# Transformer layer: three attention forms, gated merge, layer norms, squared-ReLU MLP

A Trainium2 kernel in Tile, and a series of changes to it. Each change is traced through the code, then its result is given.

The kernel builds a list of `items`, each a matmul group `mm` into one `mm` bank and an evacuation `ev` that runs one loop turn later. The fp32 operands of the projections are split into a high and a low `F32R` part, so such a product takes three matmuls; weight chunks arrive by `nc.sync` DMA in `raw` and are split into `wh` and `wl` by `pump`. Attention heads are Python generators that `step` advances between items, using six `at` banks. Most intermediates share 43 slots of tag `s`, while the transposed input and later the normalized activations use tags `XH` and `XL` with one slot each. Tile orders all engines by data dependence and by slot release.

## The inputs

The reference program's inputs, by name, type and shape:

~~~text
x: float32 [1, 512, 1024]
p: float32 [1, 1, 512, 256]
w_in: float32 [1, 1024, 10752]
da_lambda: float32 [1, 4, 64]
da_norm: float32 [1, 128]
w_branch_da: float32 [1, 512, 1024]
w_branch_sb: float32 [1, 512, 1024]
w_branch_dil: float32 [1, 512, 1024]
w_out: float32 [1, 1024, 1024]
ln1_g: float32 [1, 1024]
ln1_b: float32 [1, 1024]
w_up: float32 [1, 1024, 4096]
w_down: float32 [1, 4096, 1024]
w_ple_gate: float32 [1, 1024, 1024]
w_ple: float32 [1, 256, 1024]
ln2_g: float32 [1, 1024]
ln2_b: float32 [1, 1024]
rel_bias: float32 [32, 16]
~~~

## The kernel

This version passes the check below. Parts that the changes do not touch are left out, as marked.

~~~python
import math
from collections import deque
from contextlib import ExitStack
import numpy as np
import concourse.bass as bass
from concourse import mybir
from concourse.masks import make_identity
F32 = mybir.dt.float32
F32R = mybir.dt.float32r
BF16 = mybir.dt.bfloat16
AF = mybir.ActivationFunctionType
OP = mybir.AluOpType
S = 512
D = 1024
P = 128
FF = 4096
ALPHA = 2.0 ** 0.25
EPS = 1e-5
LAM_INIT = 0.8 - 0.6 * math.exp(0.0)
NEG = -1.0e30
REL_BUCKETS = 32
REL_MAX_DIST = 2048
OFF = {}
# ... lines 24 to 45 left out
def trunk(tc, a, out):
    nc = tc.nc
    es = ExitStack()
    with es:
        big = es.enter_context(tc.tile_pool(name="big", bufs=64))
        ring = es.enter_context(tc.tile_pool(name="ring", bufs=1))
        one = es.enter_context(tc.tile_pool(name="one", bufs=1))
        psum = es.enter_context(tc.tile_pool(name="psum", bufs=1, space=bass.MemoryType.PSUM))
        dram = es.enter_context(tc.tile_pool(name="dram", bufs=1, space=bass.MemoryType.DRAM))
        nc.scalar.preload_act_table_set("natural_log_exp_and_others")
        NSLOT = 43
        uid = [0]
        def nm(s):
            uid[0] += 1
            return f"{s}_{uid[0]}"
        def slot(name, dt=F32):
            return big.tile([P, 512], dt, name=nm(name), tag="s", bufs=NSLOT)
        def small(name, n):
            return one.tile([P, n], F32, name=nm(name), tag=f"sm{n}", bufs=12)
        def mm_bank():
            return psum.tile([P, 512], F32, name=nm("mm"), tag="mm", bufs=2)
        def at_bank():
            return psum.tile([P, 512], F32, name=nm("at"), tag="at", bufs=6)
        def mm3(ps, wh, wl, xh, xl, start, stop):
            nc.tensor.matmul(ps, wh, xh, start=start, stop=False, skip_group_check=True)
            nc.tensor.matmul(ps, wh, xl, start=False, stop=False, skip_group_check=True)
            nc.tensor.matmul(ps, wl, xh, start=False, stop=stop, skip_group_check=True)
        flip = [0]
        def cp(o, i):
            flip[0] ^= 1
            if flip[0]:
                nc.scalar.copy(o, i)
            else:
                nc.vector.tensor_copy(o, i)
        def split_psum(ps, name, scale=1.0):
            h = slot(name + "h", F32R)
            lo = slot(name + "l", F32R)
            nc.scalar.activation(h, ps, AF.Copy, scale=scale)
            nc.vector.scalar_tensor_tensor(lo, ps, scale, h.bitcast(F32), op0=OP.mult, op1=OP.subtract)
            return h, lo
        def sub_hi(o, ps, sc, hi):
            nc.vector.scalar_tensor_tensor(o, ps, sc, hi.bitcast(F32), op0=OP.mult, op1=OP.subtract)
        A, B = slice(0, 64), slice(64, 128)
        def evac_stacked(ps, name, sc):
            ta, tb = slot(name + "a", F32R), slot(name + "b", F32R)
            nc.scalar.activation(ta[A], ps[A], AF.Copy, scale=sc)
            nc.scalar.activation(tb[B], ps[B], AF.Copy, scale=sc)
            sub_hi(ta[B], ps[A], sc, ta[A])
            sub_hi(tb[A], ps[B], sc, tb[B])
            return ta, tb
        def evac_twice(ps, name, sc):
            ta, tb, lo = slot(name + "a", F32R), slot(name + "b", F32R), slot(name + "l", F32R)
            nc.scalar.activation(ta[A], ps[A], AF.Copy, scale=sc)
            nc.scalar.activation(tb[B], ps[B], AF.Copy, scale=sc)
            sub_hi(lo[A], ps[A], sc, ta[A])
            sub_hi(lo[B], ps[B], sc, tb[B])
            nc.vector.tensor_copy(ta[B], ta[A].bitcast(F32))
            nc.vector.tensor_copy(tb[A], tb[B].bitcast(F32))
            return ta, tb, lo
        def mm_pair(ps, st, tw, side, cs, cm, start, stop):
            rs = (A, B)[side]
            nc.tensor.matmul(ps, st[side][:, cs], tw[side][:, cm], start=start, stop=False, skip_group_check=True)
            nc.tensor.matmul(ps, st[side][rs, cs], tw[2][rs, cm], start=False, stop=stop, skip_group_check=True)
        RING, RAW = 8, 3
        chunks = []
        st = {"dma": 0, "split": 0, "freed": 0}
        def chunk(src, w):
            c = {"src": src, "w": w}
            chunks.append(c)
            return c
        def issue_dma():
            c = chunks[st["dma"]]
            r = ring.tile([P, 1024], F32, name=nm("raw"), tag="raw", bufs=RAW)
            c["raw"] = r[:, :c["w"]]
            nc.sync.dma_start(c["raw"], c["src"])
            st["dma"] += 1
        def issue_split():
            c = chunks[st["split"]]
            w = c["w"]
            if c.get("dst") is None:
                h = ring.tile([P, 1024], F32R, name=nm("wh"), tag="wh", bufs=RING)
                lo = ring.tile([P, 1024], F32R, name=nm("wl"), tag="wl", bufs=RING)
                parts = [(h[:, :w], lo[:, :w], 0, w)]
                c["h"], c["l"] = parts[0][:2]
            else:
                parts = c["dst"]
            for h, lo, a0, a1 in parts:
                raw = c["raw"][:, a0:a1]
                nc.scalar.copy(h, raw)
                nc.vector.tensor_sub(lo, raw, h.bitcast(F32))
            st["split"] += 1
        def pump(limit, most=2):
            n = 0
            while n < most and st["split"] < len(chunks) and st["split"] < limit + RING:
                while st["dma"] < len(chunks) and st["dma"] < st["split"] + RAW:
                    issue_dma()
                issue_split()
                n += 1
            while st["dma"] < len(chunks) and st["dma"] < st["split"] + RAW:
                issue_dma()
        items = []
        def item(cs, mm, ev, n=24, need=None):
            items.append({"c": cs, "mm": mm, "ev": ev, "need": need})
        xhT = one.tile([P, 8, 512], F32R, name="xhT", tag="XH", bufs=1)
        xlT = one.tile([P, 8, 512], F32R, name="xlT", tag="XL", bufs=1)
        xh = [xhT[:, k, :] for k in range(8)]
        xl = [xlT[:, k, :] for k in range(8)]
        xt = a["xT"]
        for i in range(4):
            c = chunk(xt[:, 2 * i:2 * i + 2, :].rearrange("p k t -> p (k t)"), 1024)
            c["x"] = i
        T = {}
        V = {}
        gate_raw = {}
        scale = {"da_q": 0.125, "sb_q": 0.125, "dl_q": 128.0 ** -0.5}
        def t_item(nt, name, j):
            c = chunk(a["wt"][nt].rearrange("p k m -> p (k m)"), 1024)
            def mm(ps):
                for k in range(8):
                    s = slice(k * P, k * P + P)
                    mm3(ps, c["h"][:, s], c["l"][:, s], xh[k], xl[k], k == 0, k == 7)
            def ev(ps):
                sc = scale.get(name, 1.0)
                if name in ("sb_k", "da_q"):
                    T[name, j] = evac_stacked(ps, name, sc)
                elif name in ("sb_q", "da_k"):
                    T[name, j] = evac_twice(ps, name, sc)
                elif name == "gate":
                    t = slot("graw")
                    cp(t, ps)
                    gate_raw[j] = t
                else:
                    t = slot(name)
                    if j < 4:
                        o, i = t, ps
                    else:
                        o = t.rearrange("p (c n) -> p c n", c=4)
                        i = ps.rearrange("p (n c) -> p c n", c=4)
                    if name == "dl_q":
                        nc.scalar.activation(o, i, AF.Copy, scale=sc)
                    else:
                        nc.vector.tensor_copy(o, i)
                    T[name, j] = t
            item([c], mm, ev)
        def v_items(nv, name, g):
            cs = [chunk(a["wv"][nv, c].rearrange("p k n -> p (k n)"), 1024) for c in range(4)]
            for tt in range(4):
                def mm(ps, tt=tt):
                    for k in range(8):
                        c = cs[k // 2]
                        s = slice((k % 2) * 512, (k % 2) * 512 + 512)
                        if name == "dl_v" and g > 0:
                            x1, x2 = xh[k][:, tt::4], xl[k][:, tt::4]
                        else:
                            x1, x2 = xh[k][:, tt * P:tt * P + P], xl[k][:, tt * P:tt * P + P]
                        nc.tensor.matmul(ps, x1, c["h"][:, s], start=k == 0, stop=False)
                        nc.tensor.matmul(ps, x1, c["l"][:, s], start=False, stop=False)
                        nc.tensor.matmul(ps, x2, c["h"][:, s], start=False, stop=k == 7)
                def ev(ps, tt=tt):
                    if name == "sb_v":
                        v = [slot(name, F32R).rearrange("p (h two d) -> p h two d", two=2, d=64) for _ in range(2)]
                        pv = ps.rearrange("p (h d) -> p h d", d=64)
                        for i in range(2):
                            hs = slice(4 * i, 4 * i + 4)
                            nc.scalar.copy(v[i][:, :, 0, :], pv[:, hs, :])
                            nc.vector.tensor_sub(v[i][:, :, 1, :], pv[:, hs, :], v[i][:, :, 0, :].bitcast(F32))
                        V[name, g, tt] = v
                    else:
                        t = slot(name)
                        cp(t, ps)
                        V[name, g, tt] = t
                item(cs if tt == 3 else [], mm, ev, need=cs)
        nt = nv = 0
        order = main_order()
        for kind, name, j in order:
# ... lines 221 to 232 left out
        def gate_sig(i, j):
            t = gate_raw.pop(8 * i + j)
            nc.scalar.activation(t, t, AF.Sigmoid)
            sg[i, j] = t
        def branch_items(j):
            c1 = chunk(a["wb1"][j].rearrange("p k m -> p (k m)"), 1024)
            c2 = chunk(a["wb2"][j].rearrange("p k m -> p (k m)"), 512)
            for i in range(3):
                def mm(ps, i=i):
                    c = c2 if i == 2 else c1
                    for k in range(4):
                        s = slice(((i % 2) * 4 + k) * P, ((i % 2) * 4 + k) * P + P)
                        h, lo = oTs[4 * i + k]
                        mm3(ps, c["h"][:, s], c["l"][:, s], h, lo, k == 0, k == 3)
                def ev(ps, i=i):
                    gate_sig(i, j)
                    g = sg.pop((i, j))
                    nc.vector.tensor_mul(g, g, ps)
                    if i == 0:
                        merged[j] = g
                    else:
                        nc.vector.tensor_add(merged[j], merged[j], g)
                    if i == 2:
                        m = merged[j]
                        h = slot("mh", F32R)
                        lo = slot("ml", F32R)
                        nc.scalar.copy(h, m)
                        nc.vector.tensor_sub(lo, m, h.bitcast(F32))
                        merged[j] = (h, lo)
                item([c1, c2] if i == 2 else [], mm, ev, need=[c1, c2])
        first_branch = [None]
        LEAD = 2
        gates = [(j, i) for j in range(8) for i in range(3)]
        for j in range(LEAD):
            for i in range(3):
                t_item(nt, "gate", 8 * i + j)
                nt += 1
        first_branch[0] = len(items)
        for j in range(8):
            branch_items(j)
            if j + LEAD < 8:
                for i in range(3):
                    t_item(nt, "gate", 8 * i + j + LEAD)
                    nt += 1
        x1 = {}
        x1T = {}
        x1Tl = {}
        acc = {}
        lnc = {}
        def ln_consts(g, b):
            for n in (g, b):
                t = [slot(n) for _ in range(2)]
                for h in range(2):
                    src = a[n]
                    nc.gpsimd.dma_start(t[h], bass.AP(tensor=src.tensor, offset=src.offset + 512 * h,
                                                      ap=[[0, P], [1, 512]]))
                lnc[n] = t
        def layer_norm(ts, g, b, fin):
            s6 = one.tile([P, 2, 6], F32, name=nm("bn6"), tag="bn6", bufs=3)
            for h in range(2):
                nc.vector.bn_stats(s6[:, h, :], ts[h])
            mv = small("mv", 2)
            nc.vector.bn_aggr(mv, s6)
            r = small("lr", 2)
            nc.vector.tensor_scalar(r[:, 0:1], mv[:, 1:2], EPS, None, op0=OP.add)
            nc.gpsimd.tensor_tensor(r[:, 0:1], r[:, 0:1], mhalf, OP.pow)
            nc.vector.scalar_tensor_tensor(r[:, 1:2], mv[:, 0:1], -1.0, r[:, 0:1], op0=OP.mult, op1=OP.mult)
            for h in range(2):
                nc.scalar.activation(ts[h], ts[h], AF.Identity, bias=r[:, 1:2], scale=r[:, 0:1])
                nc.vector.tensor_mul(ts[h], ts[h], lnc[g][h])
                nc.vector.tensor_add(ts[h], ts[h], lnc[b][h])
                fin(h, ts[h])
        xn = {}
        def load_xn(tt):
            for h in range(2):
                t = slot("xn")
                nc.gpsimd.dma_start(t, a["xn"][:, tt, 512 * h:512 * h + 512])
                xn[tt, h] = t
        ln1_done = {}
        def wout_items():
            for half in range(2):
                cs = [chunk(a["wo"][half, c].rearrange("p k n -> p (k n)"), 1024) for c in range(4)]
                for tt in range(4):
                    def mm(ps, tt=tt, cs=cs):
                        for k in range(8):
                            c = cs[k // 2]
                            s = slice((k % 2) * 512, (k % 2) * 512 + 512)
                            h, lo = merged[k]
                            q = slice(tt * P, tt * P + P)
                            nc.tensor.matmul(ps, h[:, q], c["h"][:, s], start=k == 0, stop=False)
                            nc.tensor.matmul(ps, h[:, q], c["l"][:, s], start=False, stop=False)
                            nc.tensor.matmul(ps, lo[:, q], c["h"][:, s], start=False, stop=k == 7)
                    def ev(ps, tt=tt, half=half):
                        y = xn.pop((tt, half))
                        nc.vector.scalar_tensor_tensor(y, y, ALPHA, ps, op0=OP.mult, op1=OP.add)
                        x1[tt, half] = y
                        if half:
                            pending.append(ln1_gen(tt))
                    item(cs if tt == 3 else [], mm, ev, need=cs)
        def ln1_gen(tt):
            def fin(h, t):
                pass
# ... lines 335 to 337 left out
            if not x1T:
                bh = one.tile([P, 8, 512], F32R, name="x1hT", tag="XH", bufs=1)
                bl = one.tile([P, 8, 512], F32R, name="x1lT", tag="XL", bufs=1)
# ... lines 341 to 354 left out
        def ple_items():
            cs = [chunk(a["wp"][half].rearrange("p k n -> p (k n)"), 1024) for half in range(2)]
            for half in range(2):
                for tt in range(4):
                    def mm(ps, tt=tt, half=half):
                        c = cs[half]
                        for k in range(2):
                            s = slice(k * 512, k * 512 + 512)
                            q = slice(tt * P, tt * P + P)
                            h, lo = pTs[k]
                            nc.tensor.matmul(ps, h[:, q], c["h"][:, s], start=k == 0, stop=False)
                            nc.tensor.matmul(ps, h[:, q], c["l"][:, s], start=False, stop=False)
                            nc.tensor.matmul(ps, lo[:, q], c["h"][:, s], start=False, stop=k == 1)
                    def ev(ps, tt=tt, half=half):
                        t = slot("ple")
                        cp(t, ps)
                        ple[tt, half] = t
                    item([cs[half]] if tt == 3 else [], mm, ev, need=cs)
        def pleg_items():
            for half in range(2):
                cs = [chunk(a["wg"][half, c].rearrange("p k n -> p (k n)"), 1024) for c in range(4)]
                for tt in range(4):
                    def mm(ps, tt=tt, cs=cs):
                        for k in range(8):
                            c = cs[k // 2]
                            s = slice((k % 2) * 512, (k % 2) * 512 + 512)
                            q = slice(tt * P, tt * P + P)
                            nc.tensor.matmul(ps, x1T[k][:, q], c["h"][:, s], start=k == 0, stop=False)
                            nc.tensor.matmul(ps, x1T[k][:, q], c["l"][:, s], start=False, stop=False)
                            nc.tensor.matmul(ps, x1Tl[k][:, q], c["h"][:, s], start=False, stop=k == 7)
                    def ev(ps, tt=tt, half=half):
                        g = slot("sg2")
                        nc.scalar.activation(g, ps, AF.Sigmoid)
                        nc.vector.tensor_mul(g, g, ple.pop((tt, half)))
                        t = x1[tt, half]
                        nc.vector.scalar_tensor_tensor(t, t, ALPHA, g, op0=OP.mult, op1=OP.add)
                        acc[tt, half] = t
                    item(cs if tt == 3 else [], mm, ev, need=cs)
        hid = {}
        NB = 4
        def mlp_items():
            def up(f):
                c = chunk(a["wu"][f].rearrange("p k m -> p (k m)"), 1024)
                def mm(ps):
                    for k in range(8):
                        s = slice(k * P, k * P + P)
                        mm3(ps, c["h"][:, s], c["l"][:, s], x1T[k], x1Tl[k], k == 0, k == 7)
                def ev(ps):
                    t = slot("hid")
                    nc.scalar.activation(t, ps, AF.Relu)
                    nc.vector.tensor_mul(t, t, t)
                    h = slot("hh", F32R)
                    lo = slot("hl", F32R)
                    nc.scalar.copy(h, t)
                    nc.vector.tensor_sub(lo, t, h.bitcast(F32))
                    hid[f] = (h, lo)
                item([c], mm, ev)
            def down(b):
                cs = [chunk(a["wd"][b * NB + f], 1024) for f in range(NB)]
                for tt in range(4):
                    for half in range(2):
                        def mm(ps, tt=tt, half=half):
                            q = slice(tt * P, tt * P + P)
                            s = slice(half * 512, half * 512 + 512)
                            for f in range(NB):
                                h, lo = hid[b * NB + f]
                                c = cs[f]
                                nc.tensor.matmul(ps, h[:, q], c["h"][:, s], start=f == 0, stop=False)
                                nc.tensor.matmul(ps, h[:, q], c["l"][:, s], start=False, stop=False)
                                nc.tensor.matmul(ps, lo[:, q], c["h"][:, s], start=False, stop=f == NB - 1)
                        def ev(ps, tt=tt, half=half):
                            t = acc[tt, half]
                            nc.vector.tensor_add(t, t, ps)
                            if b == FF // P // NB - 1 and half:
                                def fin(h, y):
                                    (nc.sync if h else nc.scalar).dma_start(
                                        out[0, tt * P:tt * P + P, 512 * h:512 * h + 512], y)
                                layer_norm([acc[tt, 0], acc[tt, 1]], "ln2_g", "ln2_b", fin)
                        item(cs if (tt, half) == (3, 1) else [], mm, ev, need=cs)
            nb = FF // P // NB
            for f in range(NB):
                up(f)
            for b in range(nb):
                if b + 1 < nb:
                    for f in range(NB):
                        up((b + 1) * NB + f)
                down(b)
        wout_at = len(items)
        ple_items()
        wout_items()
        pleg_items()
        mlp_items()
        for i in range(4):
            while st["dma"] < min(len(chunks), st["split"] + RAW):
                issue_dma()
            chunks[i]["dst"] = [(xh[2 * i + j], xl[2 * i + j], 512 * j, 512 * j + 512) for j in range(2)]
            issue_split()
        pump(4, 2)
        ident = one.tile([P, P], F32, name="ident")
        make_identity(nc, ident)
        identb = one.tile([P, P], BF16, name="identb")
        nc.vector.tensor_copy(identb, ident)
        mhalf = one.tile([P, 1], F32, name="mhalf")
        nc.vector.memset(mhalf, -0.5)
        ones_f = one.tile([P, P], F32, name="ones_f")
        nc.gpsimd.memset(ones_f, -1.0)
        ones_r = one.tile([P, P], F32R, name="ones_r")
        nc.vector.tensor_copy(ones_r, ones_f)
        tri_f = one.tile([P, P], F32, name="tri_f")
        nc.gpsimd.affine_select(tri_f, ones_f, pattern=[[-1, P]], compare_op=OP.is_ge, fill=0.0,
                                base=0, channel_multiplier=1)
        tri_r = one.tile([P, P], F32R, name="tri_r")
        nc.vector.tensor_copy(tri_r, tri_f)
        mask_f = one.tile([P, 2, P], F32, name="mask_f")
        nc.gpsimd.memset(mask_f, NEG)
        nc.gpsimd.affine_select(mask_f[:, 1, :], mask_f[:, 1, :], pattern=[[-1, P]], compare_op=OP.is_ge,
                                fill=0.0, base=0, channel_multiplier=1)
        mask_b = one.tile([P, 2, P], BF16, name="mask_b")
        nc.vector.tensor_copy(mask_b, mask_f)
        rel = one.tile([33, 16], F32, name="rel")
        nc.vector.memset(rel, NEG)
        nc.gpsimd.dma_start(rel[0:32, :], a["rel"])
        oh = [slot("oh") for _ in range(3)]
        ohd = a["onehot"]
        nc.gpsimd.dma_start(oh[0][:33, :], ohd[:, 0:512])
        nc.gpsimd.dma_start(oh[1][:33, :], ohd[:, 512:1024])
        nc.gpsimd.dma_start(oh[2][:33, :], ohd[:, 1024:1536])
        rv = dram.tile([16, 640], F32, name="rv")
        def rel_vec(cols, segs):
            for src, d0, n in segs:
                ps = at_bank()
                nc.tensor.matmul(ps[0:4, :n], rel[:, cols], src, start=True, stop=True)
                sb = one.tile([4, 512], F32, name=nm("rvs"), tag="rvs", bufs=2)
                nc.scalar.copy(sb[:, :n], ps[0:4, :n])
                nc.gpsimd.dma_start(rv[cols, d0:d0 + n], sb[:, :n])
        rel_vec(slice(0, 4), [(oh[0][:33, :], 0, 512), (oh[1][:33, 0:128], 512, 128)])
        rel_vec(slice(4, 8), [(oh[1][:33, 128:512], 0, 384)])
        rel_vec(slice(8, 12), [(oh[2][:33, 0:256], 0, 256)])
        rel_vec(slice(12, 16), [(oh[2][:33, 256:512], 0, 256)])
        def shifted(h0, n, m):
            outs = []
            per = 512 // m
            for i in range(0, n, per):
                t = slot("sh")
                s = rv[h0 + i:h0 + i + 1, 0:1]
                nc.gpsimd.dma_start(t.rearrange("p (h m) -> p h m", m=m),
                                    bass.AP(tensor=s.tensor, offset=s.offset,
                                            ap=[[1, P], [640, per], [1, m]]))
                f = slot("shf")
                nc.vector.tensor_copy(f.rearrange("p (h m) -> p h m", m=m)[:, :, ::-1],
                                      t.rearrange("p (h m) -> p h m", m=m))
                outs += [f[:, m * e:m * e + m] for e in range(per)]
            return outs
        tab_da = tab_g0 = tab_g1 = tab_g2 = None
        def tables():
            nonlocal tab_da, tab_g0, tab_g1, tab_g2
            tab_da = shifted(0, 4, 512)
            tab_g0 = shifted(4, 4, 256)
            tab_g1 = shifted(8, 4, 128)
            tab_g2 = shifted(12, 4, 128)
        lam = one.tile([P, 1], F32, name="lam")
        lamt = one.tile([P, 4, 64], F32, name="lamt")
        src = a["da_lambda"]
        nc.gpsimd.dma_start(lamt, bass.AP(tensor=src.tensor, offset=src.offset, ap=[[0, P], [64, 4], [1, 64]]))
        lp = one.tile([P, 2], F32, name="lp")
        for i in range(2):
            nc.vector.scalar_tensor_tensor(lamt[:, 2 * i, :], lamt[:, 2 * i, :], 1.0, lamt[:, 2 * i + 1, :],
                                           op0=OP.mult, op1=OP.mult, accum_out=lp[:, i:i + 1])
        nc.scalar.activation(lp, lp, AF.Exp)
        nc.vector.tensor_sub(lam, lp[:, 0:1], lp[:, 1:2])
        nc.vector.tensor_scalar(lam, lam, LAM_INIT, -1.0, op0=OP.add, op1=OP.mult)
        gcol = one.tile([P, 1], F32, name="gcol")
        nc.gpsimd.dma_start(gcol, a["da_norm"])
        nc.vector.tensor_scalar(gcol, gcol, 1.0 - LAM_INIT, None, op0=OP.mult)
        perm = [slot("perm") for _ in range(2)]
        for i in range(2):
            nc.gpsimd.dma_start(perm[i], a["perm"][:, 512 * i:512 * i + 512])
        exf = one.tile([P, 8], F32, name="exf")
        nc.gpsimd.dma_start(exf, a["exf"])
        pTs = {}
        def load_pT():
            for k in range(2):
                t = slot("pT")
                nc.gpsimd.dma_start(t, a["pT"][:, k, :])
                h = slot("pTh", F32R)
                lo = slot("pTl", F32R)
                nc.scalar.copy(h, t)
                nc.vector.tensor_sub(lo, t, h.bitcast(F32))
                pTs[k] = (h, lo)
        def sb_head(hd):
            pr, side = hd // 2, hd % 2
            rs = (A, B)[side]
            while ("sb_q", pr) not in T or ("sb_k", pr) not in T:
                yield
            blk = [(0, 0, 0, 512), (1, 1, 0, 384), (2, 2, 0, 256), (3, 2, 256, 256)]
            bank = [at_bank() for _ in range(3)]
            for kb, bi, c0, n in reversed(blk):
                ps = bank[bi][:, c0:c0 + n]
                mm_pair(ps, T["sb_k", pr], T["sb_q", pr], side, slice(kb * P, kb * P + P), slice(S - n, S),
                        kb != 2, False)
                if kb == 3:
                    nc.tensor.matmul(ps, identb, mask_b.rearrange("p a b -> p (a b)"), start=False, stop=False,
                                     skip_group_check=True)
                else:
                    nc.tensor.matmul(ps[:, 0:P], identb, mask_b[:, 1, :], start=False, stop=False,
                                     skip_group_check=True)
            w = [512, 384, 512]
            sph, spl = {}, {}
            for bi in (2, 1, 0):
                n = w[bi]
                ps = bank[bi][:, :n]
                e = slot("e")[:, :n]
                nc.scalar.activation(e, ps, AF.Abs)
                nc.scalar.activation(e, e, AF.Exp, scale=-1.0)
                nc.scalar.activation(e, e, AF.Ln, bias=1.0)
                nc.vector.scalar_tensor_tensor(e, ps, 0.0, e, op0=OP.max, op1=OP.add)
                h = slot("sph", F32R)[:, :n]
                lo = slot("spl", F32R)[:, :n]
                nc.vector.tensor_copy(h, e)
                nc.vector.tensor_sub(lo, e, h.bitcast(F32))
                sph[bi], spl[bi] = h, lo
            yield
            for kb, bi, c0, n in reversed(blk):
                ps = bank[bi][:, c0:c0 + n]
                for hl in (sph, spl):
                    nc.tensor.matmul(ps, tri_r, hl[bi][:, c0:c0 + n], start=False, stop=False, skip_group_check=True)
                for kb2, bi2, d0, n2 in blk[kb + 1:]:
                    for hl in (sph, spl):
                        nc.tensor.matmul(bank[bi][:, c0 + n - n2:c0 + n], ones_r, hl[bi2][:, d0:d0 + n2],
                                         start=False, stop=False, skip_group_check=True)
            ah, al = {}, {}
            for bi in (2, 1, 0):
                n = w[bi]
                e = slot("a")[:, :n]
                nc.scalar.activation(e, bank[bi][:, :n], AF.Exp)
                h = slot("ah", F32R)[:, :n]
                lo = slot("al", F32R)[:, :n]
                nc.vector.tensor_copy(h, e)
                nc.vector.tensor_sub(lo, e, h.bitcast(F32))
                ah[bi], al[bi] = h, lo
            yield
            while ("sb_v", 0, 3) not in V:
                yield
            po = at_bank()
            for kb, bi, c0, n in blk:
                v = V["sb_v", 0, kb][hd // 4][:, hd % 4]
                nc.tensor.matmul(po[:, S - n:S], v.rearrange("p two d -> p (two d)"), ah[bi][:, c0:c0 + n],
                                 start=kb == 0, stop=False, skip_group_check=True)
                nc.tensor.matmul(po[A, S - n:S], v[:, 0, :], al[bi][:, c0:c0 + n], start=False, stop=kb == 3,
                                 skip_group_check=True)
            if 4 + pr not in oT:
                oT[4 + pr] = slot("oT")
            t = slot("ot")
            nc.scalar.copy(t[A], po[B, :])
            nc.vector.tensor_add(oT[4 + pr][rs, :], po[A, :], t[A])
            yield
        da_on = {}
        da_left = {}
        def da_block(hd, qb):
            while ("da_q", hd) not in T or ("da_k", hd) not in T:
                yield
            n = (qb + 1) * P
            nk = max(n, 256)
            lg, ssum, mx = [], small("ss", 2), small("mx", 2)
            for m in range(2):
                ps = at_bank()
                mm_pair(ps[:, :nk], T["da_q", hd], T["da_k", hd], m, slice(qb * P, qb * P + P), slice(0, nk),
                        True, True)
                t = slot("lg")[:, :n]
                nc.vector.tensor_tensor_reduce(out=t, in0=ps[:, :n], in1=tab_da[hd][:, 384 - 128 * qb:512],
                                               scale=1.0, scalar=-3.0e38, op0=OP.add, op1=OP.max,
                                               accum_out=mx[:, m:m + 1])
                lg.append(t)
            nc.vector.tensor_scalar(mx, mx, -1.0, None, op0=OP.mult)
            for m in range(2):
                nc.scalar.activation(lg[m], lg[m], AF.Exp, bias=mx[:, m:m + 1], accum_out=ssum[:, m:m + 1])
            r = small("rr", 2)
            nc.vector.reciprocal(r, ssum)
            nc.vector.tensor_mul(r[:, 1:2], r[:, 1:2], lam)
            nc.vector.tensor_scalar(lg[1], lg[1], r[:, 1:2], None, op0=OP.mult)
            nc.vector.scalar_tensor_tensor(lg[0], lg[0], r[:, 0:1], lg[1], op0=OP.mult, op1=OP.add)
            yield
            tp = at_bank()
            for b in range(qb + 1):
                nc.tensor.transpose(tp[:, b * P:b * P + P], lg[0][:, b * P:b * P + P], ident)
            wT = slot("wT")[:, :n]
            cp(wT, tp[:, :n])
            yield
            while ("da_v", 0, qb) not in V:
                yield
            po = at_bank()
            for kb in range(qb + 1):
                nc.tensor.matmul(po[:, :P], wT[:, kb * P:kb * P + P], V["da_v", 0, kb][:, hd * P:hd * P + P],
                                 start=kb == 0, stop=kb == qb)
            if hd not in da_on:
                da_on[hd] = slot("on")
                da_left[hd] = 4
            scr = one.tile([P, P], F32, name=nm("scr"), tag="scr", bufs=2)
            ss = small("ms", 1)
            nc.scalar.activation(scr, po[:, :P], AF.Square, accum_out=ss)
            nc.vector.tensor_scalar(ss, ss, 1.0 / P, EPS, op0=OP.mult, op1=OP.add)
            nc.gpsimd.tensor_tensor(ss, ss, mhalf, OP.pow)
            nc.vector.tensor_scalar(da_on[hd][:, qb * P:qb * P + P], po[:, :P], ss, None, op0=OP.mult)
            da_left[hd] -= 1
            yield
            if da_left[hd] == 0:
                tp = at_bank()
                for b in range(4):
                    nc.tensor.transpose(tp[:, b * P:b * P + P], da_on[hd][:, b * P:b * P + P], ident)
                oT[hd] = slot("oT")
                nc.scalar.activation(oT[hd], tp, AF.Copy, scale=gcol)
                yield
        def dil_head(hd):
            while any(("dl_q", 4 * g + hd) not in T or ("dl_k", 4 * g + hd) not in T for g in range(3)):
                yield
            q = [T["dl_q", 4 * g + hd] for g in range(3)]
            k = [T["dl_k", 4 * g + hd] for g in range(3)]
            stt = one.tile([P, 2, 8], F32, name=nm("st"), tag="st", bufs=4)
# ... lines 673 to 675 left out
            ps0 = [at_bank(), at_bank()]
            for qb, (bi, c0, n) in enumerate(pos):
                k0 = qb * P + P - n
                nc.tensor.matmul(ps0[bi][:, c0:c0 + n], q[0][:, qb * P:qb * P + P], k[0][:, k0:k0 + n],
                                 start=True, stop=True, skip_group_check=True)
            for qb, (bi, c0, n) in enumerate(pos):
                nc.vector.tensor_tensor_reduce(out=L0[bi][:, c0:c0 + n], in0=ps0[bi][:, c0:c0 + n],
                                               in1=tab_g0[hd][:, 256 - n:256], scale=1.0, scalar=-3.0e38,
                                               op0=OP.add, op1=OP.max, accum_out=stt[:, 0, 4 + qb:5 + qb])
            nm0 = small("nm", 8)
# ... lines 686 to 710 left out
            r0 = one.tile([P, 4, 2, 4], F32, name=nm("r0"), tag="r0", bufs=2)
            nc.vector.tensor_mul(r0, stt[:, :, 4:8].rearrange("p a b -> p b a").unsqueeze(3).to_broadcast([P, 4, 2, 4]),
                                 exf[:, None, None, 0:4].to_broadcast([P, 4, 2, 4]))
            r1 = one.tile([P, 4, 2, 4], F32, name=nm("r1"), tag="r1", bufs=2)
# ... lines 715 to 723 left out
            oth = one.tile([P, 2, 8], F32, name=nm("ot"), tag="ot", bufs=2)
# ... lines 725 to 728 left out
            ex = one.tile([P, 2, 8], F32, name=nm("ex"), tag="ex", bufs=2)
# ... lines 730 to 759 left out
            for g in range(2):
# ... lines 761 to 764 left out
                t = slot("pt12")
                cp(t, tp)
                t12.append(t)
            yield
            while any(("dl_v", g, 3) not in V for g in range(3)):
                yield
            po = at_bank()
            hs = slice(hd * P, hd * P + P)
            for kb in range(4):
                n = 256 if kb < 3 else P
                nc.tensor.matmul(po[:, kb * P:kb * P + n], V["dl_v", 0, kb][:, hs],
                                 t0[kb // 2][:, (kb % 2) * 256:(kb % 2) * 256 + n], start=kb == 0, stop=False,
                                 skip_group_check=True)
            for g in range(2):
                for c in range(4):
                    nc.tensor.matmul(po[:, c::4], V["dl_v", 1 + g, c][:, hs], t12[g][:, c * P:c * P + P],
                                     start=False, stop=g == 1 and c == 3, skip_group_check=True)
            oTs[8 + hd] = split_psum(po, "oT")
            yield
        pending = []
        waiting = deque()
        for hd in range(8):
            waiting.append((3, sb_head(hd)))
        for hd in range(4):
            waiting.append((3, dil_head(hd)))
        for hd in range(4):
            for qb in range(4):
                waiting.append((2, da_block(hd, qb)))
        active = []
        BANKS = 6
        def step():
            while waiting and sum(w for w, _ in active) + waiting[0][0] <= BANKS:
                active.append(waiting.popleft())
            for e in list(active):
                try:
                    next(e[1])
                except StopIteration:
                    active.remove(e)
            for g in list(pending):
                try:
                    next(g)
                except StopIteration:
                    pending.remove(g)
        def split_out():
            for i in range(8):
                h = slot("oh", F32R)
                lo = slot("ol", F32R)
                nc.scalar.copy(h, oT[i])
                nc.vector.tensor_sub(lo, oT[i], h.bitcast(F32))
                oTs[i] = (h, lo)
        freed = 4
        prev = None
        for n, it in enumerate(items):
            if n == first_branch[0]:
                while active or waiting:
                    step()
                split_out()
            need = it["need"] or it["c"]
            while any("h" not in c for c in need):
                pump(freed, 1)
            if prev is not None:
                prev[0]["ev"](prev[1])
            if n == 6:
                tables()
            if n == wout_at - 4:
                ln_consts("ln1_g", "ln1_b")
                for tt in range(4):
                    load_xn(tt)
                load_pT()
            if n == wout_at + 24:
                ln_consts("ln2_g", "ln2_b")
            step()
            ps = mm_bank()
            it["mm"](ps)
            freed += len(it["c"])
            pump(freed)
            prev = (it, ps)
            if n + 1 < len(items) and n >= wout_at and pending:
                pass
        prev[0]["ev"](prev[1])
def _bucket(d):
    d = np.maximum(np.asarray(d, np.int64), 0)
    me = REL_BUCKETS // 2
    r = np.log(np.maximum(d, 1).astype(np.float32) / np.float32(me)) / np.float32(math.log(REL_MAX_DIST / me))
    large = me + (r * np.float32(REL_BUCKETS - me)).astype(np.int32)
    return np.where(d < me, d, np.minimum(large, REL_BUCKETS - 1))
def _constants():
    oh = np.zeros((33, 1536), np.float32)
    def fill(c0, n, dist, valid):
        b = np.where(valid, _bucket(dist), 32)
        oh[b, c0 + np.arange(n)] = 1.0
    d = np.arange(640) - 127
    fill(0, 640, d, d >= 0)
# ... lines 858 to 888 left out
    def token_major(w):
        k = w.shape[0] // 256
        return c(w.reshape(k, 2, 128, 2, 512).transpose(3, 0, 2, 1, 4))
    def col_tiles(w):
        k, m = w.shape[0] // 128, w.shape[1] // 128
        return c(w.reshape(k, 128, m, 128).transpose(2, 1, 0, 3))
# ... lines 895 to 914 left out
def kernel(**inputs):
# ... lines 916 to 922 left out
    for name, v in laid.items():
        arrays[f"in_{name}_dram"] = v
        args[name] = nc.dram_tensor(f"in_{name}_dram", v.shape, _mybir.dt.from_np(v.dtype),
                                    kind="ExternalInput").ap()
    out = nc.dram_tensor("out_0_dram", (1, S, D), F32, kind="ExternalOutput").ap()
# ... lines 928 to 932 left out
~~~

## The check

Each version is built for the chip and then run in the instruction-level simulator with its race detector on. The run must end, and the outputs must be finite and agree with the reference within bounds. A version can fail by a data race (a PSUM bank conflict among them), a semaphore race, a deadlock, NaN or inf, wrong values, a read of memory that it has not written, or a refusal by the build. The simulator fills memory that was never written with NaN and refuses most reads of bytes that still belong to an earlier tile. Tile gives a tile its slot at its first write; tiles of one tag take their slots in the order in which the code first writes them, while other ready work may be reordered; a deadlock over slots is found when the kernel is built.

## Change 1, to the kernel above

~~~diff
--- before.py
+++ after.py
@@ -533,14 +533,18 @@
         nc.gpsimd.dma_start(exf, a["exf"])
         pTs = {}
         def load_pT():
+            raw = one.tile([P, 8, 512], F32, name="pTraw", tag="XL", bufs=1)
+            hl = one.tile([P, 8, 512], F32R, name="pThl", tag="XH", bufs=1)
+            nc.gpsimd.dma_start(raw[:, 0:2, :], a["pT"])
+            nc.scalar.copy(hl[:, 0:2, :], raw[:, 0:2, :])
+            nc.vector.tensor_sub(hl[:, 2:4, :], raw[:, 0:2, :], hl[:, 0:2, :].bitcast(F32))
             for k in range(2):
-                t = slot("pT")
-                nc.gpsimd.dma_start(t, a["pT"][:, k, :])
-                h = slot("pTh", F32R)
-                lo = slot("pTl", F32R)
-                nc.scalar.copy(h, t)
-                nc.vector.tensor_sub(lo, t, h.bitcast(F32))
-                pTs[k] = (h, lo)
+                pTs[k] = (hl[:, k, :], hl[:, 2 + k, :])
+        def split_sb(pr):
+            h, lo = slot("oTh", F32R), slot("oTl", F32R)
+            nc.vector.tensor_copy(h, oT[4 + pr])
+            nc.vector.tensor_sub(lo, oT[4 + pr], h.bitcast(F32))
+            oTs[4 + pr] = (h, lo)
         def sb_head(hd):
             pr, side = hd // 2, hd % 2
             rs = (A, B)[side]
~~~

The change makes `load_pT` build its raw and split tiles under the tags `XL` and `XH` instead of in six `slot` tiles, and adds an uncalled `split_sb`. Two things are to be checked: whether every matmul on `xhT` and `xlT` can finish before `pTraw` and `pThl` take their slots, and whether the last read of `pThl` precedes the first write of `x1hT`.

`xhT` and `xlT` are read by the matmuls of `t_item` and `v_items`. With `LEAD = 2`, 24 branch items and 18 gate items lie between `first_branch[0]` and `wout_at`. The last gates, `j = 7`, are items `wout_at - 9` to `wout_at - 7`; branches 6 and 7 follow and read `oTs` instead. `load_pT` runs at `wout_at - 4`, so every read of `xhT` and `xlT` is already written. `XL` and `XH` have `bufs=1`, so `pTraw` and `pThl` wait for those matmuls. The matmuls need weight chunks and `mm` banks, nothing from `pTs`, so no circle forms, and tag `s` carries six tiles fewer.

`pTs` is read only by `ple_items`, items `wout_at` to `wout_at + 7`. They use planes 0 to 3 of `pThl`, which the copy and the subtraction write in full. `x1hT` is made in `ln1_gen`, started by `pending.append(ln1_gen(tt))` under `if half:`. The first such evacuation belongs to item `wout_at + 12`. Its slot therefore waits on eight earlier items, none of which reads `x1hT`. `split_sb` is never called.

Verdict: it passes the check.

Result: the version passed the check.

## Change 2, to the kernel above

~~~diff
--- before.py
+++ after.py
@@ -151,15 +151,21 @@
         xh = [xhT[:, k, :] for k in range(8)]
         xl = [xlT[:, k, :] for k in range(8)]
         xt = a["xT"]
-        for i in range(4):
+        def x_chunk(i):
             c = chunk(xt[:, 2 * i:2 * i + 2, :].rearrange("p k t -> p (k t)"), 1024)
-            c["x"] = i
+            c["dst"] = [(xh[2 * i + j], xl[2 * i + j], 512 * j, 512 * j + 512) for j in range(2)]
+            c["h"] = None
         T = {}
         V = {}
         gate_raw = {}
         scale = {"da_q": 0.125, "sb_q": 0.125, "dl_q": 128.0 ** -0.5}
         def t_item(nt, name, j):
+            if nt == 0:
+                x_chunk(0)
             c = chunk(a["wt"][nt].rearrange("p k m -> p (k m)"), 1024)
+            if nt == 0:
+                for i in range(1, 4):
+                    x_chunk(i)
             def mm(ps):
                 for k in range(8):
                     s = slice(k * P, k * P + P)
@@ -293,14 +299,13 @@
                 nc.vector.bn_stats(s6[:, h, :], ts[h])
             mv = small("mv", 2)
             nc.vector.bn_aggr(mv, s6)
-            r = small("lr", 2)
-            nc.vector.tensor_scalar(r[:, 0:1], mv[:, 1:2], EPS, None, op0=OP.add)
-            nc.gpsimd.tensor_tensor(r[:, 0:1], r[:, 0:1], mhalf, OP.pow)
-            nc.vector.scalar_tensor_tensor(r[:, 1:2], mv[:, 0:1], -1.0, r[:, 0:1], op0=OP.mult, op1=OP.mult)
+            r = small("lr", 1)
+            nc.vector.tensor_scalar(r, mv[:, 1:2], EPS, None, op0=OP.add)
+            nc.gpsimd.tensor_tensor(r, r, mhalf, OP.pow)
             for h in range(2):
-                nc.scalar.activation(ts[h], ts[h], AF.Identity, bias=r[:, 1:2], scale=r[:, 0:1])
-                nc.vector.tensor_mul(ts[h], ts[h], lnc[g][h])
-                nc.vector.tensor_add(ts[h], ts[h], lnc[b][h])
+                nc.vector.scalar_tensor_tensor(ts[h], ts[h], mv[:, 0:1], lnc[g][h], op0=OP.subtract, op1=OP.mult)
+            for h in range(2):
+                nc.vector.scalar_tensor_tensor(ts[h], ts[h], r, lnc[b][h], op0=OP.mult, op1=OP.add)
                 fin(h, ts[h])
         xn = {}
         def load_xn(tt):
@@ -444,12 +449,7 @@
         wout_items()
         pleg_items()
         mlp_items()
-        for i in range(4):
-            while st["dma"] < min(len(chunks), st["split"] + RAW):
-                issue_dma()
-            chunks[i]["dst"] = [(xh[2 * i + j], xl[2 * i + j], 512 * j, 512 * j + 512) for j in range(2)]
-            issue_split()
-        pump(4, 2)
+        pump(4, 6)
         ident = one.tile([P, P], F32, name="ident")
         make_identity(nc, ident)
         identb = one.tile([P, P], BF16, name="identb")
@@ -487,10 +487,6 @@
                 sb = one.tile([4, 512], F32, name=nm("rvs"), tag="rvs", bufs=2)
                 nc.scalar.copy(sb[:, :n], ps[0:4, :n])
                 nc.gpsimd.dma_start(rv[cols, d0:d0 + n], sb[:, :n])
-        rel_vec(slice(0, 4), [(oh[0][:33, :], 0, 512), (oh[1][:33, 0:128], 512, 128)])
-        rel_vec(slice(4, 8), [(oh[1][:33, 128:512], 0, 384)])
-        rel_vec(slice(8, 12), [(oh[2][:33, 0:256], 0, 256)])
-        rel_vec(slice(12, 16), [(oh[2][:33, 256:512], 0, 256)])
         def shifted(h0, n, m):
             outs = []
             per = 512 // m
@@ -508,6 +504,10 @@
         tab_da = tab_g0 = tab_g1 = tab_g2 = None
         def tables():
             nonlocal tab_da, tab_g0, tab_g1, tab_g2
+            rel_vec(slice(0, 4), [(oh[0][:33, :], 0, 512), (oh[1][:33, 0:128], 512, 128)])
+            rel_vec(slice(4, 8), [(oh[1][:33, 128:512], 0, 384)])
+            rel_vec(slice(8, 12), [(oh[2][:33, 0:256], 0, 256)])
+            rel_vec(slice(12, 16), [(oh[2][:33, 256:512], 0, 256)])
             tab_da = shifted(0, 4, 512)
             tab_g0 = shifted(4, 4, 256)
             tab_g1 = shifted(8, 4, 128)
@@ -541,6 +541,11 @@
                 nc.scalar.copy(h, t)
                 nc.vector.tensor_sub(lo, t, h.bitcast(F32))
                 pTs[k] = (h, lo)
+        def split_sb(pr):
+            h, lo = slot("oTh", F32R), slot("oTl", F32R)
+            nc.vector.tensor_copy(h, oT[4 + pr])
+            nc.vector.tensor_sub(lo, oT[4 + pr], h.bitcast(F32))
+            oTs[4 + pr] = (h, lo)
         def sb_head(hd):
             pr, side = hd // 2, hd % 2
             rs = (A, B)[side]
@@ -607,6 +612,8 @@
             t = slot("ot")
             nc.scalar.copy(t[A], po[B, :])
             nc.vector.tensor_add(oT[4 + pr][rs, :], po[A, :], t[A])
+            if side:
+                split_sb(pr)
             yield
         da_on = {}
         da_left = {}
@@ -661,8 +668,10 @@
                 tp = at_bank()
                 for b in range(4):
                     nc.tensor.transpose(tp[:, b * P:b * P + P], da_on[hd][:, b * P:b * P + P], ident)
-                oT[hd] = slot("oT")
-                nc.scalar.activation(oT[hd], tp, AF.Copy, scale=gcol)
+                h, lo = slot("oTh", F32R), slot("oTl", F32R)
+                nc.scalar.activation(h, tp, AF.Copy, scale=gcol)
+                nc.vector.scalar_tensor_tensor(lo, tp, gcol, h.bitcast(F32), op0=OP.mult, op1=OP.subtract)
+                oTs[hd] = (h, lo)
                 yield
         def dil_head(hd):
             while any(("dl_q", 4 * g + hd) not in T or ("dl_k", 4 * g + hd) not in T for g in range(3)):
@@ -791,7 +800,7 @@
             for qb in range(4):
                 waiting.append((2, da_block(hd, qb)))
         active = []
-        BANKS = 6
+        BANKS = 8
         def step():
             while waiting and sum(w for w, _ in active) + waiting[0][0] <= BANKS:
                 active.append(waiting.popleft())
@@ -805,32 +814,26 @@
                     next(g)
                 except StopIteration:
                     pending.remove(g)
-        def split_out():
-            for i in range(8):
-                h = slot("oh", F32R)
-                lo = slot("ol", F32R)
-                nc.scalar.copy(h, oT[i])
-                nc.vector.tensor_sub(lo, oT[i], h.bitcast(F32))
-                oTs[i] = (h, lo)
         freed = 4
         prev = None
         for n, it in enumerate(items):
             if n == first_branch[0]:
                 while active or waiting:
                     step()
-                split_out()
             need = it["need"] or it["c"]
             while any("h" not in c for c in need):
                 pump(freed, 1)
             if prev is not None:
                 prev[0]["ev"](prev[1])
+            pump(freed)
             if n == 6:
                 tables()
-            if n == wout_at - 4:
+            if n == wout_at - 9:
+                load_pT()
+            if n == wout_at - 1:
                 ln_consts("ln1_g", "ln1_b")
                 for tt in range(4):
                     load_xn(tt)
-                load_pT()
             if n == wout_at + 24:
                 ln_consts("ln2_g", "ln2_b")
             step()
~~~

The change queues the x chunks around the first weight chunk, shortens `layer_norm`, splits head outputs early, raises `BANKS`, and moves `rel_vec`, `load_pT` and the `ln1` loads. Two things are to be checked: whether `xh` and `xl` are split before the first matmul reads them, and whether the tag `s` has slots for `load_pT` at `wout_at - 9` ahead of the remaining `graw` tiles.

`t_item` with `nt == 0` queues x chunk 0, the weight chunk and x chunks 1 to 3 in a row. `pump(4, 6)` has room for six splits ahead of the item loop, and each matmul depends on the split that wrote its operand. The break lies at the other place.

At `wout_at - 9` the next item is the first gate of `j = 7`, and branch 5 has just been evacuated. Tag `s` then holds 12 `oTs` pairs (24), six `merged` pairs (12) and three `graw` tiles of `j = 6`: 39 of 43. In `load_pT`, `k = 0` raises this to 42, and its subtraction frees `pT`, leaving 41. For `k = 1`, `pT` and `pTh` fill slots 42 and 43, and `pTl` has none.

That `pT` is freed only by the subtraction that writes `pTl`. The `graw` and `oTs` tiles are freed by branches 6 and 7, which come after the three gates of `j = 7`. Two of those gates take both `mm` banks; their evacuations write `graw`, queued in `s` behind `pTl`. The third gate gets no bank, so branch 6 never starts: the circle is closed.

Verdict: it deadlocks.

Result: the version deadlocked.

~~~text
DeadlockException: Deadlock detected!
Tile pTl_1086_5278 (needed by I-5280, InstTensorTensor from kernel.py::542) is waiting for a slot of tag 's' of pool 'big' (bufs=43); all of that tag's slots are held by graw_1059_5138, graw_1064_5171, graw_1069_5204, mh_1001_4779, mh_1027_4941, mh_1053_5103, mh_1079_5265, mh_949_4455, mh_975_4617, ml_1002_4780, ml_1028_4942, ml_1054_5104, ml_1080_5266, ml_950_4456, ml_976_4618, oTh_160_744, oTh_235_1087, oTh_304_1408, oTh_373_1729, oTh_502_2472, oTh_514_2536, oTh_592_2989, oTh_671_3375, oTh_761_3725, oTh_844_4060, oTh_907_4298, oTh_937_4390, oTl_161_745, oTl_236_1088, oTl_305_1409, oTl_374_17 [cut]
Tile mm_1097_5347 (needed by I-5348, InstMatmult from kernel.py::70) is waiting for a slot of tag 'mm' of pool 'psum' (bufs=2); all of that tag's slots are held by mm_1087_5281, mm_1092_5314.
[cut]
~~~

## Change 3, on top of change 1

This one passes the check and is taken as given; later changes start from it.

~~~diff
--- before.py
+++ after.py
@@ -151,15 +151,21 @@
         xh = [xhT[:, k, :] for k in range(8)]
         xl = [xlT[:, k, :] for k in range(8)]
         xt = a["xT"]
-        for i in range(4):
+        def x_chunk(i):
             c = chunk(xt[:, 2 * i:2 * i + 2, :].rearrange("p k t -> p (k t)"), 1024)
-            c["x"] = i
+            c["dst"] = [(xh[2 * i + j], xl[2 * i + j], 512 * j, 512 * j + 512) for j in range(2)]
+            c["h"] = None
         T = {}
         V = {}
         gate_raw = {}
         scale = {"da_q": 0.125, "sb_q": 0.125, "dl_q": 128.0 ** -0.5}
         def t_item(nt, name, j):
+            if nt == 0:
+                x_chunk(0)
             c = chunk(a["wt"][nt].rearrange("p k m -> p (k m)"), 1024)
+            if nt == 0:
+                for i in range(1, 4):
+                    x_chunk(i)
             def mm(ps):
                 for k in range(8):
                     s = slice(k * P, k * P + P)
@@ -293,14 +299,13 @@
                 nc.vector.bn_stats(s6[:, h, :], ts[h])
             mv = small("mv", 2)
             nc.vector.bn_aggr(mv, s6)
-            r = small("lr", 2)
-            nc.vector.tensor_scalar(r[:, 0:1], mv[:, 1:2], EPS, None, op0=OP.add)
-            nc.gpsimd.tensor_tensor(r[:, 0:1], r[:, 0:1], mhalf, OP.pow)
-            nc.vector.scalar_tensor_tensor(r[:, 1:2], mv[:, 0:1], -1.0, r[:, 0:1], op0=OP.mult, op1=OP.mult)
+            r = small("lr", 1)
+            nc.vector.tensor_scalar(r, mv[:, 1:2], EPS, None, op0=OP.add)
+            nc.gpsimd.tensor_tensor(r, r, mhalf, OP.pow)
             for h in range(2):
-                nc.scalar.activation(ts[h], ts[h], AF.Identity, bias=r[:, 1:2], scale=r[:, 0:1])
-                nc.vector.tensor_mul(ts[h], ts[h], lnc[g][h])
-                nc.vector.tensor_add(ts[h], ts[h], lnc[b][h])
+                nc.vector.scalar_tensor_tensor(ts[h], ts[h], mv[:, 0:1], lnc[g][h], op0=OP.subtract, op1=OP.mult)
+            for h in range(2):
+                nc.vector.scalar_tensor_tensor(ts[h], ts[h], r, lnc[b][h], op0=OP.mult, op1=OP.add)
                 fin(h, ts[h])
         xn = {}
         def load_xn(tt):
@@ -444,12 +449,7 @@
         wout_items()
         pleg_items()
         mlp_items()
-        for i in range(4):
-            while st["dma"] < min(len(chunks), st["split"] + RAW):
-                issue_dma()
-            chunks[i]["dst"] = [(xh[2 * i + j], xl[2 * i + j], 512 * j, 512 * j + 512) for j in range(2)]
-            issue_split()
-        pump(4, 2)
+        pump(4, 6)
         ident = one.tile([P, P], F32, name="ident")
         make_identity(nc, ident)
         identb = one.tile([P, P], BF16, name="identb")
@@ -487,10 +487,6 @@
                 sb = one.tile([4, 512], F32, name=nm("rvs"), tag="rvs", bufs=2)
                 nc.scalar.copy(sb[:, :n], ps[0:4, :n])
                 nc.gpsimd.dma_start(rv[cols, d0:d0 + n], sb[:, :n])
-        rel_vec(slice(0, 4), [(oh[0][:33, :], 0, 512), (oh[1][:33, 0:128], 512, 128)])
-        rel_vec(slice(4, 8), [(oh[1][:33, 128:512], 0, 384)])
-        rel_vec(slice(8, 12), [(oh[2][:33, 0:256], 0, 256)])
-        rel_vec(slice(12, 16), [(oh[2][:33, 256:512], 0, 256)])
         def shifted(h0, n, m):
             outs = []
             per = 512 // m
@@ -508,6 +504,10 @@
         tab_da = tab_g0 = tab_g1 = tab_g2 = None
         def tables():
             nonlocal tab_da, tab_g0, tab_g1, tab_g2
+            rel_vec(slice(0, 4), [(oh[0][:33, :], 0, 512), (oh[1][:33, 0:128], 512, 128)])
+            rel_vec(slice(4, 8), [(oh[1][:33, 128:512], 0, 384)])
+            rel_vec(slice(8, 12), [(oh[2][:33, 0:256], 0, 256)])
+            rel_vec(slice(12, 16), [(oh[2][:33, 256:512], 0, 256)])
             tab_da = shifted(0, 4, 512)
             tab_g0 = shifted(4, 4, 256)
             tab_g1 = shifted(8, 4, 128)
@@ -611,6 +611,8 @@
             t = slot("ot")
             nc.scalar.copy(t[A], po[B, :])
             nc.vector.tensor_add(oT[4 + pr][rs, :], po[A, :], t[A])
+            if side:
+                split_sb(pr)
             yield
         da_on = {}
         da_left = {}
@@ -665,8 +667,10 @@
                 tp = at_bank()
                 for b in range(4):
                     nc.tensor.transpose(tp[:, b * P:b * P + P], da_on[hd][:, b * P:b * P + P], ident)
-                oT[hd] = slot("oT")
-                nc.scalar.activation(oT[hd], tp, AF.Copy, scale=gcol)
+                h, lo = slot("oTh", F32R), slot("oTl", F32R)
+                nc.scalar.activation(h, tp, AF.Copy, scale=gcol)
+                nc.vector.scalar_tensor_tensor(lo, tp, gcol, h.bitcast(F32), op0=OP.mult, op1=OP.subtract)
+                oTs[hd] = (h, lo)
                 yield
         def dil_head(hd):
             while any(("dl_q", 4 * g + hd) not in T or ("dl_k", 4 * g + hd) not in T for g in range(3)):
@@ -795,7 +799,7 @@
             for qb in range(4):
                 waiting.append((2, da_block(hd, qb)))
         active = []
-        BANKS = 6
+        BANKS = 8
         def step():
             while waiting and sum(w for w, _ in active) + waiting[0][0] <= BANKS:
                 active.append(waiting.popleft())
@@ -809,32 +813,26 @@
                     next(g)
                 except StopIteration:
                     pending.remove(g)
-        def split_out():
-            for i in range(8):
-                h = slot("oh", F32R)
-                lo = slot("ol", F32R)
-                nc.scalar.copy(h, oT[i])
-                nc.vector.tensor_sub(lo, oT[i], h.bitcast(F32))
-                oTs[i] = (h, lo)
         freed = 4
         prev = None
         for n, it in enumerate(items):
             if n == first_branch[0]:
                 while active or waiting:
                     step()
-                split_out()
             need = it["need"] or it["c"]
             while any("h" not in c for c in need):
                 pump(freed, 1)
             if prev is not None:
                 prev[0]["ev"](prev[1])
+            pump(freed)
             if n == 6:
                 tables()
-            if n == wout_at - 4:
+            if n == wout_at - 9:
+                load_pT()
+            if n == wout_at - 1:
                 ln_consts("ln1_g", "ln1_b")
                 for tt in range(4):
                     load_xn(tt)
-                load_pT()
             if n == wout_at + 24:
                 ln_consts("ln2_g", "ln2_b")
             step()
~~~

## Change 4, on top of change 3

~~~diff
--- before.py
+++ after.py
@@ -533,13 +533,14 @@
         nc.gpsimd.dma_start(exf, a["exf"])
         pTs = {}
         def load_pT():
-            raw = one.tile([P, 8, 512], F32, name="pTraw", tag="XL", bufs=1)
-            hl = one.tile([P, 8, 512], F32R, name="pThl", tag="XH", bufs=1)
-            nc.gpsimd.dma_start(raw[:, 0:2, :], a["pT"])
-            nc.scalar.copy(hl[:, 0:2, :], raw[:, 0:2, :])
-            nc.vector.tensor_sub(hl[:, 2:4, :], raw[:, 0:2, :], hl[:, 0:2, :].bitcast(F32))
             for k in range(2):
-                pTs[k] = (hl[:, k, :], hl[:, 2 + k, :])
+                t = slot("pT")
+                nc.gpsimd.dma_start(t, a["pT"][:, k, :])
+                h = slot("pTh", F32R)
+                lo = slot("pTl", F32R)
+                nc.scalar.copy(h, t)
+                nc.vector.tensor_sub(lo, t, h.bitcast(F32))
+                pTs[k] = (h, lo)
         def split_sb(pr):
             h, lo = slot("oTh", F32R), slot("oTl", F32R)
             nc.vector.tensor_copy(h, oT[4 + pr])
@@ -827,9 +828,9 @@
             pump(freed)
             if n == 6:
                 tables()
-            if n == wout_at - 9:
+            if n == wout_at - 24:
                 load_pT()
-            if n == wout_at - 1:
+            if n == wout_at - 6:
                 ln_consts("ln1_g", "ln1_b")
                 for tt in range(4):
                     load_xn(tt)
~~~

The change returns `load_pT` to six `slot` tiles, calls it at `wout_at - 24`, and moves the `ln1` constants and `load_xn` to `wout_at - 6`. Two things are to be checked: whether `NSLOT` covers `oTs`, `merged`, `graw` and the held `pTs` tiles through the remaining branches, and whether the `ln1` and `xn` tiles can obtain slots ahead of the later `mh` and `ml`.

With `LEAD = 2`, item `wout_at - 24` is the first of branch 3. Tag `s` holds 24 for `oTs`, 6 for three `merged` pairs and 6 `graw` of `j = 3, 4`: 36. `load_pT` adds at most six, to 42, and leaves four tiles held until `ple_items`. After branch 4 the sum is 24 + 10 + 3 + 4 = 41. The gates of `j = 6` bring 44 requests; the third obtains its slot once branch 5's second evacuation frees a `graw`. Branch 5's third evacuation frees another, leaving 24 + 10 + 4 + 3 `graw` of `j = 6` + the sum in `merged[5]` = 42. `mh` takes slot 43, and `ml` has none.

`merged[5]` is freed only by the subtraction that writes `ml`. Other slots return through branches 6 and 7, behind the gates of `j = 7`. Two of these fill both `mm` banks, and their `graw` tiles queue in `s` behind `ml`. The third gate and branch 6 get no bank. This closes the circle.

The `ln1` and `xn` tiles are written at `wout_at - 6`, after this point; branches 6 and 7 could release `oTs` for them without a new `s` tile.

Verdict: it deadlocks.

Result: the version deadlocked.

~~~text
DeadlockException: Deadlock detected!
Tile ml_1086_5278 (needed by I-5280, InstTensorTensor from kernel.py::266) is waiting for a slot of tag 's' of pool 'big' (bufs=43); all of that tag's slots are held by graw_1039_4988, graw_1065_5150, graw_1070_5183, graw_1075_5216, mh_1001_4779, mh_1033_4953, mh_1059_5115, mh_1085_5277, mh_949_4455, mh_975_4617, ml_1002_4780, ml_1034_4954, ml_1060_5116, ml_950_4456, ml_976_4618, oTh_160_744, oTh_235_1087, oTh_304_1408, oTh_373_1729, oTh_502_2472, oTh_514_2536, oTh_592_2989, oTh_671_3375, oTh_761_3725, oTh_844_4060, oTh_907_4298, oTh_937_4390, oTl_161_745, oTl_236_1088, oTl_305_1409, oTl_374_1 [cut]
Tile mm_1097_5347 (needed by I-5348, InstMatmult from kernel.py::70) is waiting for a slot of tag 'mm' of pool 'psum' (bufs=2); all of that tag's slots are held by mm_1087_5281, mm_1092_5314.
[cut]
~~~

## Change 5, on top of change 3

~~~diff
--- before.py
+++ after.py
@@ -267,7 +267,7 @@
                         merged[j] = (h, lo)
                 item([c1, c2] if i == 2 else [], mm, ev, need=[c1, c2])
         first_branch = [None]
-        LEAD = 2
+        LEAD = 3
         gates = [(j, i) for j in range(8) for i in range(3)]
         for j in range(LEAD):
             for i in range(3):
@@ -533,13 +533,14 @@
         nc.gpsimd.dma_start(exf, a["exf"])
         pTs = {}
         def load_pT():
-            raw = one.tile([P, 8, 512], F32, name="pTraw", tag="XL", bufs=1)
-            hl = one.tile([P, 8, 512], F32R, name="pThl", tag="XH", bufs=1)
-            nc.gpsimd.dma_start(raw[:, 0:2, :], a["pT"])
-            nc.scalar.copy(hl[:, 0:2, :], raw[:, 0:2, :])
-            nc.vector.tensor_sub(hl[:, 2:4, :], raw[:, 0:2, :], hl[:, 0:2, :].bitcast(F32))
             for k in range(2):
-                pTs[k] = (hl[:, k, :], hl[:, 2 + k, :])
+                t = slot("pT")
+                nc.gpsimd.dma_start(t, a["pT"][:, k, :])
+                h = slot("pTh", F32R)
+                lo = slot("pTl", F32R)
+                nc.scalar.copy(h, t)
+                nc.vector.tensor_sub(lo, t, h.bitcast(F32))
+                pTs[k] = (h, lo)
         def split_sb(pr):
             h, lo = slot("oTh", F32R), slot("oTl", F32R)
             nc.vector.tensor_copy(h, oT[4 + pr])
@@ -827,9 +828,9 @@
             pump(freed)
             if n == 6:
                 tables()
-            if n == wout_at - 9:
+            if n == wout_at - 24:
                 load_pT()
-            if n == wout_at - 1:
+            if n == wout_at - 6:
                 ln_consts("ln1_g", "ln1_b")
                 for tt in range(4):
                     load_xn(tt)
~~~

The change raises `LEAD` to 3, returns `load_pT` to six `slot` tiles at `wout_at - 24`, and moves the `ln1` constants and `load_xn` to `wout_at - 6`. Two things are to be checked: whether the tag `s` can hold the extra `graw` tiles before the first branch, and whether `NSLOT` covers `oTs`, `merged`, `graw` and `pTs` when the last gates are evacuated.

`LEAD = 3` writes nine `graw` tiles for `j = 0, 1, 2` ahead of the first branch. Once `while active or waiting: step()` has drained the generators, the branch phase opens with 24 `oTs` tiles and nine `graw`, 33 of 43. The shortage comes later.

There are now 39 items from `first_branch[0]` to `wout_at`, so `wout_at - 24` is the first gate of `j = 5`, just after branch 2. Tag `s` holds 24 + 6 for three `merged` pairs + 6 `graw` of `j = 3, 4` = 36. `load_pT` adds at most six, to 42, and keeps four tiles, making 40. The gates of `j = 5` fill all 43. Branch 3 frees two `graw`, spends them on `mh` and `ml`, then frees its sum: 42. The first gate of `j = 6` takes slot 43, and the second gate's `graw` has none.

The second and third gates of `j = 6` now hold both `mm` banks, since their evacuations wait in `s`. The next matmul, branch 4's first, needs a bank. Only branches 4 to 6 free the `graw` of `j = 4` to 6; `oTs` is needed through branch 7, and `pTs` and `merged` are read from `wout_at` on. No slot can return.

Verdict: it deadlocks.

Result: the version deadlocked.

~~~text
DeadlockException: Deadlock detected!
Tile graw_1059_5120 (needed by I-5121, InstTensorCopy from kernel.py::79) is waiting for a slot of tag 's' of pool 'big' (bufs=43); all of that tag's slots are held by graw_1001_4784, graw_1006_4817, graw_1028_4925, graw_1033_4958, graw_1038_4991, graw_1054_5087, graw_996_4751, mh_1016_4878, mh_1048_5052, mh_964_4554, mh_990_4716, ml_1017_4879, ml_1049_5053, ml_965_4555, ml_991_4717, oTh_160_744, oTh_235_1087, oTh_304_1408, oTh_373_1729, oTh_502_2472, oTh_514_2536, oTh_592_2989, oTh_671_3375, oTh_761_3725, oTh_844_4060, oTh_913_4333, oTh_952_4489, oTl_161_745, oTl_236_1088, oTl_305_1409, oTl_3 [cut]
Tile mm_1065_5155 (needed by I-5156, InstMatmult from kernel.py::70) is waiting for a slot of tag 'mm' of pool 'psum' (bufs=2); all of that tag's slots are held by mm_1055_5089, mm_1060_5122.
[cut]
~~~
